# Transformer block with grouped attention, state-space branch and gated feed-forward

A Trainium2 kernel in Tile, and a series of changes to it. Each change is traced through the code, then its result is given.

The kernel runs one block over 512 tokens of width 1024: an RMS norm, grouped attention and a state-space branch, a gated merge, an output projection and a convolved, gated feed-forward. Weights stream in the order of `pieces`: `make_piece` loads `raw` by DMA, ScalarE copies it to `hi` as F32R, VectorE writes the remainder to `lo`, and each of the three tags has three slots. Each product with a weight is summed in PSUM from three matmul passes, hi by high, hi by low and lo by high. Generators in `sides`, advanced by `tick()`, weave norms, attention chains and state-space steps between the matmuls. `manual_schedule` keeps TensorE, ScalarE and VectorE in written order, and semaphores between engines come from tracked reads and writes of tiles.

## The inputs

The reference program's inputs, by name, type and shape:

~~~text
x: float32 [1, 512, 1024]
norm1_g: float32 [1, 1024]
w_in: float32 [1, 1024, 12832]
ssd_conv_w: float32 [1, 4, 4096]
ssd_conv_b: float32 [1, 4096]
dt_bias: float32 [1, 32]
a_log: float32 [1, 32]
d_skip: float32 [1, 32]
ssd_norm_g: float32 [1, 2048]
w_ssd_proj: float32 [1, 2048, 1024]
q_norm_g: float32 [1, 64]
k_norm_g: float32 [1, 64]
w_attn_proj: float32 [1, 512, 1024]
w_out: float32 [1, 1024, 1024]
norm2_g: float32 [1, 1024]
w_up: float32 [1, 1024, 5632]
ffn_conv_w: float32 [1, 3, 5632]
ffn_conv_b: float32 [1, 5632]
w_down: float32 [1, 2816, 1024]
~~~

## The kernel

This version passes the check below.

~~~python
from contextlib import ExitStack
import concourse.bass as bass
import concourse.tile as tile
from concourse import mybir
from concourse.masks import make_identity
from concourse._compat import with_exitstack
F32 = mybir.dt.float32
F32R = mybir.dt.float32r
AF = mybir.ActivationFunctionType
ALU = mybir.AluOpType
AX = mybir.AxisListType
PSUM = bass.MemoryType.PSUM
DRAM = bass.MemoryType.DRAM
P = 128
S = 512
NT = S // P
D = 1024
KD = D // P
EPS = 1e-6
NEG = -1.0e30
LAG = 2
ORDERED = lambda E: {E.PE, E.Activation, E.DVE}
Z0, XS0, B0, C0, DT0 = 0, 2048, 4096, 5120, 6144
Q0, K0, V0, GS0, GA0 = 6176, 7712, 9248, 10784, 11808
DFF = 2816
NF = DFF // P
@with_exitstack
def kernel_body(
    ctx: ExitStack,
    tc: tile.TileContext,
    x, norm1_g, w_in, ssd_conv_w, ssd_conv_b, dt_bias, a_log, d_skip, ssd_norm_g,
    w_ssd_proj, q_norm_g, k_norm_g, w_attn_proj, w_out, norm2_g, w_up,
    ffn_conv_w, ffn_conv_b, w_down, out,
):
    nc = tc.nc
    x, out = x[0], out[0]
    w_in, w_ssd_proj, w_attn_proj, w_out, w_up, w_down = (
        w[0] for w in (w_in, w_ssd_proj, w_attn_proj, w_out, w_up, w_down))
    def stt(o, a, s, b, op0, op1):
        nc.vector.scalar_tensor_tensor(o, a, s, b, op0=op0, op1=op1)
    def pool(name, side="left", bufs=1):
        return tc.tile_pool(name=name, bufs=bufs, side=side, reuse_waits="tile")
    cp = ctx.enter_context(pool("const"))
    wp = ctx.enter_context(pool("weights"))
    pp = ctx.enter_context(tc.tile_pool(name="psum", bufs=1, space=PSUM))
    dp = ctx.enter_context(tc.tile_pool(name="dram", bufs=1, space=DRAM))
    def bank(tag, name):
        return pp.tile([P, 512], F32, tag=tag, name=name, bufs={"mm": 4, "tr": 2, "aux": 2}[tag])
    def chan_piece(w, c0, n, k0=0, nk=KD):
        return w[k0 * P:(k0 + nk) * P, c0:c0 + n].rearrange("(k p) c -> p k c", p=P)
    pieces = []
    for g in range(3):
        for c0 in (V0, Q0, K0):
            pieces += [chan_piece(w_in, c0 + g * 512, 512, k, 2) for k in range(0, KD, 2)]
    for g in range(8):
        pieces += [chan_piece(w_in, c, P) for c in (
            B0 + g * P, C0 + g * P, XS0 + g * 256, XS0 + g * 256 + P, Z0 + g * 256, Z0 + g * 256 + P)]
    pieces += [chan_piece(w_in, c0 + m * P, P) for c0 in (GS0, GA0) for m in range(KD)]
    pieces += [chan_piece(w_attn_proj, m * 256, 256, 0, 4) for m in range(4)]
    pieces += [chan_piece(w_ssd_proj, m * 512, 512, k, 2) for m in range(2) for k in range(0, 16, 2)]
    pieces += [chan_piece(w_out, n * 512, 512, k, 2) for n in range(2) for k in range(0, KD, 2)]
    pieces += [chan_piece(w_up, i * DFF + m * P, P) for m in range(NF) for i in range(2)]
    pieces += [chan_piece(w_down, n * 512, 512, k, 2) for n in range(2) for k in range(0, NF, 2)]
    made = []
    used = [0]
    def make_piece():
        n = len(made)
        if n == len(pieces):
            return
        src = pieces[n]
        shape = [P, src.shape[1], src.shape[2]]
        raw = wp.tile(shape, F32, tag="raw", name=f"raw{n}", bufs=3)
        nc.sync.dma_start(raw, src)
        hi = wp.tile(shape, F32R, tag="whi", name=f"whi{n}", bufs=3)
        lo = wp.tile(shape, F32R, tag="wlo", name=f"wlo{n}", bufs=3)
        nc.scalar.copy(hi, raw)
        nc.vector.tensor_sub(lo, raw, hi.bitcast(F32))
        made.append((hi, lo))
    def next_piece(ahead=1):
        i = used[0]
        used[0] += 1
        while len(made) < min(i + 1 + ahead, len(pieces)):
            make_piece()
        return made[i]
    sides = []
    def tick():
        for s in list(sides):
            if s[1] > 0:
                s[1] -= 1
                continue
            try:
                s[1] = (next(s[0]) or 1) - 1
            except StopIteration:
                sides.remove(s)
    def start(gen, wait=0):
        sides.append([gen, wait])
    def finish():
        while sides:
            tick()
    def mm_chan(ps, w, xh, xl, c=0, n=P, nk=KD, t0=0, nt=S, ticks=True):
        hi, lo = w
        i, total = 0, 3 * nk
        for a, b in ((hi, xh), (hi, xl), (lo, xh)):
            for k in range(nk):
                nc.tensor.matmul(ps[:, t0:t0 + nt], a[:, k, c:c + n], b[:, k, t0:t0 + nt],
                                 start=(i == 0), stop=(i == total - 1))
                i += 1
                if ticks and i == 12 and total > 12:
                    tick()
    ET = mybir.EngineType
    ctx.enter_context(tc.manual_schedule(engines=ORDERED(ET)))
    ident = cp.tile([P, P], F32, tag="ident", name="ident")
    make_identity(nc, ident)
    ones = cp.tile([P, P], F32, tag="ones", name="ones")
    nc.vector.memset(ones, 1.0)
    nhalf = cp.tile([P, 1], F32, tag="nhalf", name="nhalf")
    nc.vector.memset(nhalf, -0.5)
    epsb = cp.tile([P, 1], F32, tag="epsb", name="epsb")
    nc.vector.memset(epsb, EPS)
    triu = cp.tile([P, P], F32, tag="triu", name="triu")
    nc.gpsimd.affine_select(out=triu, in_=ones, pattern=[[1, P]], compare_op=ALU.is_ge,
                            fill=0.0, base=0, channel_multiplier=-1)
    tril = cp.tile([P, P], F32, tag="tril", name="tril")
    nc.gpsimd.affine_select(out=tril, in_=ones, pattern=[[-1, P]], compare_op=ALU.is_ge,
                            fill=0.0, base=0, channel_multiplier=1)
    sc = cp.tile([P, 368], F32, tag="sc", name="sc")
    CW, CB, GS, FB, FW = 0, 128, 168, 192, 236
    qkg = cp.tile([P, 2], F32, tag="qkg", name="qkg")
    dsk = cp.tile([P, 16], F32, tag="dsk", name="dsk")
    acs = cp.tile([P, NT, 32], F32, tag="acs", name="acs")
    dtt = cp.tile([P, NT, 32], F32, tag="dtt", name="dtt")
    dtd = cp.tile([P, NT, 32], F32, tag="dtd", name="dtd")
    cdec = cp.tile([P, NT, 32], F32, tag="cdec", name="cdec")
    wdh = cp.tile([P, KD, 32], F32R, tag="wdh", name="wdh")
    wdl = cp.tile([P, KD, 32], F32R, tag="wdl", name="wdl")
    scr_a = dp.tile([32, S], F32, tag="scr_a", name="scr_a")
    scr_e = dp.tile([32, S], F32, tag="scr_e", name="scr_e")
    stat = dp.tile([S, 3, 16], F32, tag="stat", name="stat")
    scr_v = dp.tile([8, S], F32, tag="scr_v", name="scr_v")
    scr_r = dp.tile([8, S], F32, tag="scr_r", name="scr_r")
    scr_f = dp.tile([24, S], F32, tag="scr_f", name="scr_f")
    comb_cm = pool("comb")
    comb = comb_cm.__enter__()
    hT_cm = pool("hT")
    hT = hT_cm.__enter__()
    hh = hT.tile([P, KD, S], F32R, tag="hh", name="hh")
    hl = hT.tile([P, KD, S], F32R, tag="hl", name="hl")
    ap_cm = pool("attn_out", side="right")
    ap = ap_cm.__enter__()
    ah = ap.tile([P, 4, S], F32R, tag="ah", name="ah")
    al = ap.tile([P, 4, S], F32R, tag="al", name="al")
    yp_cm = pool("ssd_y", side="right")
    yp = yp_cm.__enter__()
    ysb = yp.tile([P, 16, S], F32, tag="ysb", name="ysb")
    def wide(b):
        return ysb[:, b:b + 2, :].rearrange("p a b -> p (a b)")
    def rstd(ss, rs, n):
        nc.vector.tensor_scalar(ss, ss, 1.0 / n, EPS, op0=ALU.mult, op1=ALU.add)
        nc.gpsimd.tensor_tensor(rs, ss, nhalf.broadcast_to(tuple(ss.shape)) if ss.shape[1] > 1 else nhalf, op=ALU.pow)
    def transpose_split(hn, t, name, oh, ol):
        for half in range(2):
            ps = bank("tr", f"tr_{name}{t}_{half}")
            for k in range(4):
                kk = half * 4 + k
                nc.tensor.transpose(ps[:, k * P:(k + 1) * P], hn[:, kk * P:(kk + 1) * P], ident)
            p3 = ps.rearrange("p (k t) -> p k t", k=4)
            o = (slice(None), slice(half * 4, half * 4 + 4), slice(t * P, (t + 1) * P))
            nc.scalar.copy(oh[o], p3)
            nc.vector.tensor_sub(ol[o], p3, oh[o].bitcast(F32))
    gbr = ysb[0:1, 14:16, :].rearrange("p a b -> p (a b)")
    nc.sync.dma_start(wide(0), x[0:P, :])
    nc.sync.dma_start(gbr, norm1_g)
    nc.sync.dma_start(wide(2), x[P:2 * P, :])
    make_piece()
    for t in range(2, NT):
        nc.sync.dma_start(wide(2 * t), x[t * P:(t + 1) * P, :])
    gb1 = []
    for i in range(2):
        ps = bank("aux", f"ps_gb{i}")
        nc.tensor.matmul(ps, ones[0:1, :], gbr[:, i * 512:(i + 1) * 512], start=True, stop=True)
        gb1.append(ps)
    for t in range(NT):
        xt, hn = wide(2 * t), wide(8 + 2 * (t % 2))
        ss = cp.tile([P, 1], F32, tag="ss", name=f"ss_{t}", bufs=4)
        rs = cp.tile([P, 1], F32, tag="rs", name=f"rs_{t}", bufs=4)
        nc.scalar.activation(wide(12), xt, AF.Square, accum_out=ss)
        rstd(ss, rs, D)
        for i in range(2):
            c = slice(i * 512, (i + 1) * 512)
            stt(hn[:, c], xt[:, c], rs, gb1[i], ALU.mult, ALU.mult)
        transpose_split(hn, t, "x", hh, hl)
    def params():
        r1, r2, r3, r4 = (ysb[:n, 12, i * P:(i + 1) * P] for i, n in enumerate((128, 108, 88, 44)))
        nc.sync.dma_start(r1, ssd_conv_w[0].rearrange("k (b p) -> (k b) p", p=P))
        o = 0
        for v, n in ((ssd_conv_b, 32), (norm1_g, 8), (ssd_norm_g, 16), (norm2_g, 8), (ffn_conv_b, 44)):
            nc.sync.dma_start(r2[o:o + n, :], v[0].rearrange("(b p) -> b p", p=P))
            o += n
        nc.sync.dma_start(r3, ffn_conv_w[0, 0:2].rearrange("k (b p) -> (k b) p", p=P))
        nc.sync.dma_start(r4, ffn_conv_w[0, 2].rearrange("(b p) -> b p", p=P))
        for j, v in enumerate((q_norm_g, k_norm_g)):
            for i in range(2):
                nc.sync.dma_start(qkg[i * 64:(i + 1) * 64, j:j + 1], v[0].unsqueeze(1))
        nc.vector.tensor_scalar(qkg[:, 0:1], qkg[:, 0:1], 0.125, None, op0=ALU.mult)
        for i in range(2):
            nc.sync.dma_start(dsk[i * 64:(i + 1) * 64, :],
                              d_skip[0].rearrange("(b i) -> i b", i=2)[i].partition_broadcast(64))
        yield 3
        ps = bank("tr", "ps_sc")
        o = 0
        for r, n in ((r1, 128), (r2, 108), (r3, 88), (r4, 44)):
            nc.tensor.transpose(ps[:, o:o + n], r, ident[:n, :n])
            o += n
        nc.vector.tensor_copy(sc, ps[:, :368])
    def time_steps():
        def small(i):
            return ysb[:, 13, i * P:(i + 1) * P] if i < 4 else ysb[:, 15, (i - 4) * P:(i - 3) * P]
        wdt = ysb[:, 14, 0:256].rearrange("p (k c) -> p k c", k=KD)
        nc.sync.dma_start(wdt, chan_piece(w_in, DT0, 32))
        dtb = cp.tile([32, 1], F32, tag="dtb", name="dtb")
        nc.sync.dma_start(dtb, dt_bias[0].unsqueeze(1))
        abc = cp.tile([P, 32], F32, tag="abc", name="abc")
        nc.sync.dma_start(abc, a_log[0].partition_broadcast(P))
        yield 2
        nc.scalar.copy(wdh, wdt)
        nc.vector.tensor_sub(wdl, wdt, wdh.bitcast(F32))
        nc.scalar.activation(abc, abc, AF.Exp)
        yield 1
        ps = bank("aux", "ps_dt")
        mm_chan(ps[:32, :], (wdh, wdl), hh, hl, n=32, ticks=False)
        dtr = ysb[0:32, 12, :]
        nc.scalar.activation(dtr, ps[:32, :], AF.Identity, bias=dtb, scale=1.0)
        yield 1
        ps = bank("aux", "ps_dtT")
        for c in range(NT):
            nc.tensor.transpose(ps[:, c * 32:(c + 1) * 32], dtr[:, c * P:(c + 1) * P], ident[:32, :32])
        v, e, r, s_, s2, h = (small(i) for i in range(6))
        nc.vector.tensor_copy(v, ps[:, :P])
        stt(e, v, -1.0, v, ALU.mult, ALU.max)
        nc.scalar.activation(e, e, AF.Exp, scale=-1.0)
        yield 1
        nc.vector.tensor_scalar(r, e, 2.0, None, op0=ALU.add)
        nc.vector.reciprocal(r, r)
        nc.vector.tensor_mul(s_, e, r)
        nc.vector.tensor_mul(s2, s_, s_)
        nc.vector.tensor_scalar(h, s2, 1.0 / 17, None, op0=ALU.mult)
        yield 1
        for d in (15, 13, 11, 9, 7, 5, 3):
            stt(h, h, 1.0 / d, s2, ALU.add, ALU.mult)
        stt(h, h, 1.0, s_, ALU.add, ALU.mult)
        yield 1
        nc.vector.tensor_scalar(v, v, 0.0, None, op0=ALU.max)
        dt2 = dtt.rearrange("p c h -> p (c h)")
        stt(dt2, h, 2.0, v, ALU.mult, ALU.add)
        av = small(6)
        stt(av.rearrange("p (c h) -> p c h", c=NT), dtt, -1.0, abc.unsqueeze(1).broadcast_to((P, NT, 32)),
            ALU.mult, ALU.mult)
        yield 1
        ps = bank("aux", "ps_acs")
        nc.tensor.matmul(ps[:, 0:P], triu, av, start=True, stop=True)
        nc.tensor.matmul(ps[:, P:2 * P], ones, av, start=True, stop=True)
        acs2 = acs.rearrange("p c h -> p (c h)")
        nc.vector.tensor_copy(acs2, ps[:, 0:P])
        nc.scalar.activation(cdec.rearrange("p c h -> p (c h)"), ps[:, P:2 * P], AF.Exp)
        dd, ea = small(1), small(2)
        nc.vector.tensor_sub(dd, ps[:, P:2 * P], acs2)
        nc.vector.tensor_scalar(dd, dd, 0.0, None, op0=ALU.min)
        nc.scalar.activation(dd, dd, AF.Exp)
        nc.vector.tensor_mul(dtd.rearrange("p c h -> p (c h)"), dt2, dd)
        nc.scalar.activation(ea, acs2, AF.Exp)
        yield 2
        ps = bank("aux", "ps_acsT")
        nc.tensor.transpose(ps[:, 0:P], acs2, ident)
        nc.tensor.transpose(ps[:, P:2 * P], ea, ident)
        at = ysb[:, 14, 256:512].rearrange("p (j l) -> p j l", j=2)
        nc.vector.tensor_copy(at, ps[:, :2 * P].rearrange("p (j l) -> p j l", j=2))
        for j, scr in enumerate((scr_a, scr_e)):
            for c in range(NT):
                nc.sync.dma_start(scr[:, c * P:(c + 1) * P], at[c * 32:(c + 1) * 32, j, :])
    start(params())
    start(time_steps(), 6)
    aa_cm = pool("attn_a", side="right")
    aa = aa_cm.__enter__()
    ab_cm = pool("attn_b", side="right")
    ab = ab_cm.__enter__()
    mneg = aa.tile([P, 3, P], F32, tag="mneg", name="mneg")
    for j, src in enumerate((triu, tril)):
        nc.vector.tensor_scalar(mneg[:, j, :], src, -NEG, NEG, op0=ALU.mult, op1=ALU.add)
    res4 = aa.tile([P, 4], F32, tag="res4", name="res4")
    nc.vector.reduce_sum(res4, ident.rearrange("p (a b) -> p b a", b=4), axis=AX.X)
    nc.vector.tensor_mul(mneg[:, 2, :].rearrange("p (a b) -> p a b", b=4),
                         tril.rearrange("p (a b) -> p a b", b=4),
                         res4.unsqueeze(1).broadcast_to((P, 32, 4)))
    nc.vector.tensor_scalar(mneg[:, 2, :], mneg[:, 2, :], -NEG, NEG, op0=ALU.mult, op1=ALU.add)
    kz = aa.tile([P, 4, 2, S], F32, tag="kz", name="kz")
    nc.gpsimd.memset(kz[64:128, :, 0, :], 0.0)
    nc.gpsimd.memset(kz[0:64, :, 1, :], 0.0)
    vts = [(aa, ab)[i].tile([P, NT, 512], F32, tag=f"vt{i}", name=f"vt{i}") for i in range(2)]
    qts = [(aa, ab)[i].tile([P, 4, S], F32, tag=f"qt{i}", name=f"qt{i}") for i in range(2)]
    sts = [comb.tile([P, NT, 2, 8], F32, tag=f"st{g}", name=f"st{g}") for g in range(3)]
    def tok(g, k, b, h):
        if g == 0:
            return h[:, k, b * P:(b + 1) * P]
        return h[:, k, :].rearrange("p (i q) -> p q i", q=4)[:, b, :]
    def proj_tok(g, name, fin):
        pss = [bank("mm", f"ps_{name}{b}") for b in range(NT)]
        for kq in range(4):
            hi, lo = next_piece()
            for b in range(NT):
                for j, (w, xx) in enumerate(((hi, hh), (hi, hl), (lo, hh))):
                    for k in range(2):
                        nc.tensor.matmul(pss[b], tok(g, kq * 2 + k, b, xx), w[:, k, :],
                                         start=(kq == 0 and j == 0 and k == 0),
                                         stop=(kq == 3 and j == 2 and k == 1))
                if kq == 3:
                    fin(b, pss[b])
                if b % 2:
                    tick()
    def norm_heads(which, g, b, ps):
        nm = f"{which}_{g}_{b}"
        qr = ab.tile([P, 512], F32, tag="qr", name=f"qr{nm}", bufs=4)
        nc.scalar.copy(qr, ps)
        sq = ab.tile([P, 512], F32, tag="qsq", name=f"qsq{nm}", bufs=1)
        nc.scalar.activation(sq, qr, AF.Square)
        ss = ab.tile([P, 8], F32, tag="qss", name=f"qss{nm}", bufs=4)
        nc.vector.reduce_sum(ss, sq.rearrange("p (h d) -> p h d", h=8), axis=AX.X)
        rs = ab.tile([P, 8], F32, tag="qrs", name=f"qrs{nm}", bufs=4)
        rstd(ss, rs, 64)
        def later():
            q3 = qr.rearrange("p (h d) -> p h d", h=8)
            nc.vector.tensor_mul(q3, q3, rs.unsqueeze(2).broadcast_to((P, 8, 64)))
            yield 1
            ps = bank("tr", f"ps_tq{nm}")
            for j in range(4):
                nc.tensor.transpose(ps[:, j * P:(j + 1) * P], qr[:, j * P:(j + 1) * P], ident)
            p3 = ps.rearrange("p (j t) -> p j t", j=4)
            bs = slice(b * P, (b + 1) * P)
            if which == 0:
                nc.scalar.activation(qts[g % 2][:, :, bs], p3, AF.Copy, scale=qkg[:, 0:1])
            else:
                nc.scalar.activation(kz[0:64, :, 0, bs], p3[0:64], AF.Copy, scale=qkg[0:64, 1:2])
                nc.vector.tensor_scalar(kz[64:128, :, 1, bs], p3[64:128], qkg[64:128, 1:2], None, op0=ALU.mult)
        start(later(), 1)
    pv = {}
    def chain(g, j, b, nb):
        nm = f"{g}_{j}_{b}"
        qt, vt, st = qts[g % 2], vts[g % 2], sts[g]
        nk = 2 if (g == 0 and b > 0) else 1
        n = nk * P
        k0 = (b - nk + 1) * P
        w = nb * 2 * n
        ps = bank("aux", f"ps_s{nm}")
        for i in range(nb):
            nc.tensor.matmul(ps[:, i * 2 * n:(i + 1) * 2 * n], qt[:, j, (b + i) * P:(b + i + 1) * P],
                             kz[:, j, :, k0 + i * P:k0 + i * P + n], start=True, stop=True)
        s = aa.tile([P, 512], F32, tag="s", name=f"s{nm}", bufs=3)
        s3 = s[:, :w].rearrange("p (r k) -> p r k", k=n)
        mk = mneg[:, 2] if g == 2 else mneg[:, 2 - nk:2].rearrange("p a k -> p (a k)")
        nc.vector.tensor_add(s3, ps[:, :w].rearrange("p (r k) -> p r k", k=n),
                             mk.unsqueeze(1).broadcast_to((P, 2 * nb, n)))
        top = aa.tile([P, 4], F32, tag="top", name=f"top{nm}", bufs=3)
        nc.vector.reduce_max(top[:, :2 * nb], s3, axis=AX.X)
        neg = aa.tile([P, 4], F32, tag="neg", name=f"neg{nm}", bufs=3)
        nc.vector.tensor_scalar(neg[:, :2 * nb], top[:, :2 * nb], -1.0, None, op0=ALU.mult)
        nc.vector.tensor_copy(st[:, b:b + nb, 0, 2 * j:2 * j + 2],
                              top[:, :2 * nb].rearrange("p (b h) -> p b h", h=2))
        for i in range(nb):
            for h in range(2):
                nc.scalar.activation(s3[:, 2 * i + h], s3[:, 2 * i + h], AF.Exp, bias=neg[:, 2 * i + h:2 * i + h + 1],
                                     accum_out=st[:, b + i, 1, 2 * j + h:2 * j + h + 1])
        yield LAG
        pst = bank("tr", f"ps_pt{nm}")
        for o in range(0, w, P):
            nc.tensor.transpose(pst[:, o:o + P], s[:, o:o + P], ident)
        pt = aa.tile([P, 512], F32, tag="pt", name=f"pt{nm}", bufs=2)
        if b % 2:
            nc.scalar.copy(pt[:, :w], pst[:, :w])
        else:
            nc.vector.tensor_copy(pt[:, :w], pst[:, :w])
        yield 1
        if b == 0:
            pv[g, j] = bank("aux", f"ps_pv{g}_{j}")
        pso = pv[g, j]
        for i in range(nb):
            for h in range(2):
                for kb in range(nk):
                    o = ((i * 2 + h) * nk + kb) * P
                    nc.tensor.matmul(pso[h * 64:(h + 1) * 64, (b + i) * P:(b + i + 1) * P],
                                     vt[:, b + i - nk + 1 + kb, (2 * j + h) * 64:(2 * j + h + 1) * 64],
                                     pt[:, o:o + P], start=(kb == 0), stop=(kb == nk - 1))
        if b + nb == NT:
            o = ysb[:, 4 + 4 * g + j, :]
            if g == 0:
                nc.vector.tensor_copy(o, pso)
            else:
                nc.vector.tensor_copy(o.rearrange("p (i q) -> p q i", q=4), pso.rearrange("p (q i) -> p q i", q=4))
            if j == 3:
                for c in range(NT):
                    dst = (stat[c * P:(c + 1) * P, g, :] if g == 0 else
                           stat.rearrange("(i q) g s -> q i g s", q=4)[c, :, g, :])
                    nc.sync.dma_start(dst, st[:, c].rearrange("p a h -> p (a h)"))
                if g == 2:
                    start(combine(), 1)
    def launch(g):
        nb = 1 if g == 0 else 2
        for j in range(4):
            for b in range(0, NT, nb):
                start(chain(g, j, b, nb))
                yield 1
    def combine():
        st = comb.tile([P, NT, 3, 2, 8], F32, tag="cst", name="cst")
        nc.sync.dma_start(st, stat.rearrange("(t p) g (a h) -> p t g a h", p=P, a=2))
        yield 2
        mx = comb.tile([P, NT, 8], F32, tag="mx", name="mx")
        nc.vector.tensor_max(mx, st[:, :, 0, 0, :], st[:, :, 1, 0, :])
        nc.vector.tensor_max(mx, mx, st[:, :, 2, 0, :])
        f = comb.tile([P, NT, 3, 8], F32, tag="f", name="f")
        for g in range(3):
            nc.vector.tensor_sub(f[:, :, g, :], st[:, :, g, 0, :], mx)
        nc.scalar.activation(f, f, AF.Exp)
        den = comb.tile([P, NT, 8], F32, tag="den", name="den")
        tmp = comb.tile([P, NT, 3, 8], F32, tag="tmp", name="tmp")
        for g in range(3):
            nc.vector.tensor_mul(tmp[:, :, g, :], f[:, :, g, :], st[:, :, g, 1, :])
        nc.vector.tensor_add(den, tmp[:, :, 0, :], tmp[:, :, 1, :])
        nc.vector.tensor_add(den, den, tmp[:, :, 2, :])
        nc.vector.reciprocal(den, den)
        for g in range(3):
            nc.vector.tensor_mul(f[:, :, g, :], f[:, :, g, :], den)
        yield 1
        ps = bank("tr", "ps_fT")
        for t in range(NT):
            nc.tensor.transpose(ps[:24, t * P:(t + 1) * P], f[:, t].rearrange("p g h -> p (g h)"), ident)
        ft = comb.tile([24, S], F32, tag="ft", name="ft")
        nc.vector.tensor_copy(ft, ps[:24, :])
        nc.sync.dma_start(scr_f, ft)
        yield 2
        fbs = {}
        def load(j, g):
            fbs[j, g] = comb.tile([P, S], F32, tag="fb", name=f"fb{j}_{g}", bufs=3)
            for i in range(2):
                r = g * 8 + 2 * j + i
                nc.sync.dma_start(fbs[j, g][i * 64:(i + 1) * 64, :], scr_f[r, :].partition_broadcast(64))
        for g in range(3):
            load(0, g)
        yield 2
        for j in range(4):
            acc = ysb[:, 4 + j, :]
            for g in range(3):
                num = ysb[:, 4 + 4 * g + j, :]
                nc.vector.tensor_mul(num, num, fbs[j, g])
                if g > 0:
                    nc.vector.tensor_add(acc, acc, num)
                if j < 3:
                    load(j + 1, g)
            nc.scalar.copy(ah[:, j, :], acc)
            yield 1
            nc.vector.tensor_sub(al[:, j, :], acc, ah[:, j, :].bitcast(F32))
            yield 1
    for g in range(3):
        proj_tok(g, f"v{g}_", lambda b, ps: nc.scalar.copy(vts[g % 2][:, b, :], ps))
        for which in (0, 1):
            proj_tok(g, f"qk{which}{g}_", lambda b, ps: norm_heads(which, g, b, ps))
        start(launch(g), 4)
    sa_cm = pool("ssd_a")
    late = {}
    def conv4(ps, blk, acc):
        nc.scalar.activation(acc, ps, AF.Identity, bias=sc[:, CB + blk:CB + blk + 1],
                             scale=sc[:, CW + 96 + blk:CW + 97 + blk])
        for sh in (1, 2, 3):
            i = CW + (3 - sh) * 32 + blk
            stt(acc[:, sh:], ps[:, :S - sh], sc[:, i:i + 1], acc[:, sh:], ALU.mult, ALU.add)
    decay = {}
    def load_decay(g):
        if g < 8:
            hs = slice(4 * g, 4 * g + 4)
            bc = late["b"].tile([P, 4, S], F32, tag="bc", name=f"bc_{g}", bufs=2)
            nc.sync.dma_start(bc, scr_a[hs, :].partition_broadcast(P))
            eb = late["b"].tile([P, 2, S], F32, tag="eb", name=f"eb_{g}", bufs=2)
            for i in range(2):
                nc.sync.dma_start(eb[i * 64:(i + 1) * 64],
                                  scr_e[hs, :].rearrange("(b i) l -> i b l", i=2)[i].partition_broadcast(64))
            decay[g] = bc, eb
    def ssd_side(g, bct, xst, zs, at):
        sp = late["b"]
        def T(tag, shape, bufs=1):
            return sp.tile(shape, F32, tag=tag, name=f"{tag}_{g}", bufs=bufs)
        hs = slice(4 * g, 4 * g + 4)
        mt, eb = decay[g]
        m4 = mt.rearrange("p h (c l) -> p h c l", c=NT)
        nc.vector.tensor_sub(m4, acs[:, :, hs].rearrange("p c h -> p h c").unsqueeze(3).broadcast_to((P, 4, NT, P)), m4)
        yield 1
        nc.scalar.activation(mt, mt, AF.Relu)
        nc.scalar.activation(mt, mt, AF.Exp, scale=-1.0)
        yield at["cb"]
        cbm = T("cbm", [P, NT, P])
        ps = bank("aux", f"ps_cb{g}")
        for c in range(NT):
            cs = slice(c * P, (c + 1) * P)
            nc.tensor.matmul(ps[:, cs], bct[:, 0, cs], bct[:, 1, cs], start=True, stop=True)
        nc.vector.tensor_mul(cbm, ps.rearrange("p (c l) -> p c l", c=NT),
                             triu.unsqueeze(1).broadcast_to((P, NT, P)))
        btok = T("btok", [P, 3, P])
        ps = bank("tr", f"ps_bt{g}")
        for c in range(3):
            nc.tensor.transpose(ps[:, c * P:(c + 1) * P], bct[:, 0, c * P:(c + 1) * P], ident)
        nc.scalar.copy(btok.rearrange("p c n -> p (c n)"), ps[:, :3 * P])
        yield 1
        nc.vector.tensor_mul(m4, m4, cbm.unsqueeze(1).broadcast_to((P, 4, NT, P)))
        yield at["x"]
        xdt = T("xdt", [P, NT, 4, 64])
        xdc = T("xdc", [P, 3, 4, 64])
        for hf in range(2):
            ps = bank("tr", f"ps_xt{g}_{hf}")
            for c in range(2):
                for j in range(2):
                    o = c * 256 + j * P
                    t0 = (2 * hf + c) * P
                    nc.tensor.transpose(ps[:, o:o + P], xst[:, j, t0:t0 + P], ident)
            p4 = ps.rearrange("p (c h d) -> p c h d", c=2, h=4)
            cc = slice(2 * hf, 2 * hf + 2)
            nc.vector.tensor_mul(xdt[:, cc], p4, dtt[:, cc, hs].unsqueeze(3).broadcast_to((P, 2, 4, 64)))
            n = 2 - hf
            cc = slice(2 * hf, 2 * hf + n)
            nc.vector.tensor_mul(xdc[:, cc], p4[:, :n], dtd[:, cc, hs].unsqueeze(3).broadcast_to((P, n, 4, 64)))
            yield 1
        prev = T("prev", [P, 3, 4, 64])
        for c in range(3):
            ps = bank("aux", f"ps_st{g}_{c}")
            nc.tensor.matmul(ps[:, :256], btok[:, c, :], xdc[:, c].rearrange("p h d -> p (h d)"),
                             start=True, stop=True)
            p3 = ps[:, :256].rearrange("p (h d) -> p h d", h=4)
            if c == 0:
                nc.vector.tensor_copy(prev[:, 0], p3)
            else:
                nc.vector.tensor_mul(prev[:, c], prev[:, c - 1],
                                     cdec[:, c, hs].unsqueeze(2).broadcast_to((P, 4, 64)))
                nc.vector.tensor_add(prev[:, c], prev[:, c], p3)
        yield at["y"]
        sq = T("sq", [P, 2, S])
        for j in range(2):
            b = 2 * g + j
            y = ysb[:, b, :]
            psy = bank("aux", f"ps_y{g}_{j}")
            for c in range(NT):
                cs = slice(c * P, (c + 1) * P)
                for i in range(2):
                    nc.tensor.matmul(psy[i * 64:(i + 1) * 64, cs], xdt[:, c, 2 * j + i, :],
                                     mt[:, 2 * j + i, cs], start=True, stop=True)
            pso = bank("aux", f"ps_o{g}_{j}")
            for c in range(1, NT):
                cs = slice(c * P, (c + 1) * P)
                nc.tensor.matmul(pso[:, cs], prev[:, c - 1, 2 * j:2 * j + 2, :].rearrange("p h d -> p (h d)"),
                                 bct[:, 1, cs], start=True, stop=True)
            stt(y, xst[:, j, :], dsk[:, b:b + 1], psy, ALU.mult, ALU.add)
            nc.vector.tensor_mul(sq[:, j, P:], pso[:, P:], eb[:, j, P:])
            nc.vector.tensor_add(y[:, P:], y[:, P:], sq[:, j, P:])
            nc.vector.tensor_mul(y, y, zs[:, j, :])
            nc.scalar.activation(sq[:, j, :], y, AF.Square)
            yield 2 - j
        load_decay(g + 2)
        nc.gpsimd.tensor_add(sq[:, 0, :], sq[:, 0, :], sq[:, 1, :])
        yield 2
        ps = bank("aux", f"ps_n{g}")
        nc.tensor.matmul(ps[0:1, :], ones[:, 0:1], sq[:, 0, :], start=True, stop=True)
        vv = T("vv", [1, S])
        nc.scalar.activation(vv, ps[0:1, :], AF.Identity, bias=epsb[0:1], scale=1.0 / 256)
        nc.sync.dma_start(scr_v[g], vv)
        yield 2
        rv = T("rv", [P, NT], 2)
        nc.sync.dma_start(rv, scr_v[g].rearrange("(p c) -> p c", c=NT))
        yield 2
        nc.gpsimd.tensor_tensor(rv, rv, nhalf.broadcast_to((P, NT)), op=ALU.pow)
        nc.sync.dma_start(scr_r[g].rearrange("(p c) -> p c", c=NT), rv)
    def silus(*tiles):
        for o in tiles:
            nc.scalar.activation(o, o, AF.Silu)
        yield 1
    normal = {"cb": 5, "x": 2, "y": 2}
    tiles = {}
    def branch_tiles(g):
        tiles[g] = [late["a"].tile([P, 2, S], F32, tag=t, name=f"{t}_{g}", bufs=2) for t in ("bct", "xst", "zs")]
    for g in range(8):
        if g > 0:
            branch_tiles(g)
        if g > 1:
            side = ssd_side(g, *tiles[g], normal if g > 2 else {"cb": 1, "x": 1, "y": 2})
            start(side, 0 if g > 2 else 6)
        banks = []
        for i in range(6):
            w = next_piece()
            banks.append(bank("mm", f"ps_ssd{g}_{i}"))
            mm_chan(banks[i], w, hh, hl)
            if (g, i) == (0, 1):
                ab_cm.__exit__(None, None, None)
                late["a"] = sa_cm.__enter__()
                branch_tiles(0)
            if (g, i) != (0, 0):
                bct, xst, zs = tiles[g]
                for k in ((0, 1) if (g, i) == (0, 1) else (i,)):
                    if k < 2:
                        conv4(banks[k], 16 + 8 * k + g, bct[:, k, :])
                    elif k < 4:
                        conv4(banks[k], 2 * g + k - 2, xst[:, k - 2, :])
                    else:
                        nc.scalar.copy(zs[:, k - 4, :], banks[k])
            if i % 2 and g > 0:
                start(silus(tiles[g][i // 2]), 1)
            tick()
            if (g, i) == (1, 1):
                assert not any(s[0].__name__ in ("chain", "launch") for s in sides)
                aa_cm.__exit__(None, None, None)
                sb_cm = pool("ssd_b", side="right")
                late["b"] = sb_cm.__enter__()
                load_decay(0)
                load_decay(1)
                start(ssd_side(0, *tiles[0], {"cb": 1, "x": 1, "y": 1}), 1)
                start(ssd_side(1, *tiles[1], {"cb": 5, "x": 2, "y": 1}), 2)
                start(silus(*tiles[0]), 1)
    def gate(m, o):
        w = next_piece()
        ps = bank("mm", f"ps_gate{m}")
        mm_chan(ps, w, hh, hl)
        nc.scalar.activation(o, ps, AF.Sigmoid)
        tick()
    early = [late["a"].tile([P, 2, S], F32, tag=t, name=f"{t}_gate", bufs=2) for t in ("bct", "xst", "zs")]
    for m in range(6):
        gate(m, early[m // 2][:, m % 2, :])
    finish()
    sb_cm.__exit__(None, None, None)
    gp_cm = pool("gates", side="right")
    gp = gp_cm.__enter__()
    gt = gp.tile([P, 16, S], F32, tag="gt", name="gt")
    for i in range(3):
        nc.gpsimd.tensor_copy(gt[:, 2 * i:2 * i + 2, :], early[i])
    sa_cm.__exit__(None, None, None)
    for m in range(6, 16):
        if m < 14:
            g = m - 6
            rr = gp.tile([P, S], F32, tag="rr", name=f"rr{g}", bufs=2)
            nc.sync.dma_start(rr, scr_r[g].partition_broadcast(P))
            for b in (2 * g, 2 * g + 1):
                stt(ysb[:, b, :], ysb[:, b, :], sc[:, GS + b:GS + b + 1], rr, ALU.mult, ALU.mult)
        gate(m, gt[:, m, :])
    for m2 in range(4):
        w = next_piece()
        for j in range(2):
            m = 2 * m2 + j
            ps = bank("mm", f"ps_ap{m}")
            mm_chan(ps, w, ah, al, c=j * P, nk=4)
            nc.vector.tensor_mul(gt[:, 8 + m, :], gt[:, 8 + m, :], ps)
    hT_cm.__exit__(None, None, None)
    comb_cm.__exit__(None, None, None)
    mp_cm = pool("merged")
    mp = mp_cm.__enter__()
    mh = mp.tile([P, KD, S], F32R, tag="mh", name="mh")
    ml = mp.tile([P, KD, S], F32R, tag="ml", name="ml")
    with pool("ysplit") as sp:
        splits = {}
        def split_y(n):
            if n not in splits and n < 16:
                splits[n] = []
                for k in range(2):
                    b = (n % 8) * 2 + k
                    yh = sp.tile([P, S], F32R, tag="yh", name=f"yh{n}_{k}", bufs=6)
                    yl = sp.tile([P, S], F32R, tag="yl", name=f"yl{n}_{k}", bufs=6)
                    nc.scalar.copy(yh, ysb[:, b, :])
                    nc.vector.tensor_sub(yl, ysb[:, b, :], yh.bitcast(F32))
                    splits[n].append((yh, yl))
            return splits.get(n)
        for m4 in range(2):
            pss = [bank("mm", f"ps_sp{m4}_{j}") for j in range(4)]
            for k2 in range(8):
                hi, lo = next_piece()
                ys = split_y(8 * m4 + k2)
                split_y(8 * m4 + k2 + 1)
                for j in range(4):
                    cs = slice(j * P, (j + 1) * P)
                    for i, (w, xi) in enumerate(((hi, 0), (hi, 1), (lo, 0))):
                        for k in range(2):
                            nc.tensor.matmul(pss[j], w[:, k, cs], ys[k][xi],
                                             start=(k2 == 0 and i == 0 and k == 0),
                                             stop=(k2 == 7 and i == 2 and k == 1))
            for j in range(4):
                m = m4 * 4 + j
                nc.vector.tensor_mul(gt[:, m, :], gt[:, m, :], pss[j])
                nc.vector.tensor_add(gt[:, m, :], gt[:, m, :], gt[:, 8 + m, :])
                nc.scalar.copy(mh[:, m, :], gt[:, m, :])
                nc.vector.tensor_sub(ml[:, m, :], gt[:, m, :], mh[:, m, :].bitcast(F32))
    gp_cm.__exit__(None, None, None)
    yp_cm.__exit__(None, None, None)
    ap_cm.__exit__(None, None, None)
    x1_cm = pool("x1", side="right")
    x1p = x1_cm.__enter__()
    x1 = x1p.tile([P, NT, D], F32, tag="x1", name="x1")
    h2h = x1p.tile([P, KD, S], F32R, tag="h2h", name="h2h")
    h2l = x1p.tile([P, KD, S], F32R, tag="h2l", name="h2l")
    nc.sync.dma_start(x1, x.rearrange("(t p) d -> p t d", p=P))
    def mm_tok(xh, xl, nk, name, fin, last):
        pss = [bank("mm", f"ps_{name}{b}") for b in range(NT)]
        def part(b, k0, w):
            for j, (ww, xx) in enumerate(((w[0], xh), (w[0], xl), (w[1], xh))):
                for k in range(2):
                    nc.tensor.matmul(pss[b], xx[:, k0 + k, b * P:(b + 1) * P], ww[:, k, :],
                                     start=(k0 == 0 and j == 0 and k == 0),
                                     stop=(k0 == nk - 2 and j == 2 and k == 1))
        for k0 in range(0, nk - 2 * last, 2):
            w = next_piece()
            for b in range(NT):
                part(b, k0, w)
        ws = [next_piece() for _ in range(last)]
        for b in range(NT):
            for i, w in enumerate(ws):
                part(b, nk - 2 * last + 2 * i, w)
            fin(b, pss[b])
            tick()
    np_cm = pool("norm2", side="right")
    n2 = np_cm.__enter__()
    gb2 = n2.tile([P, D], F32, tag="gb2", name="gb2")
    nc.sync.dma_start(gb2, norm2_g[0].partition_broadcast(P))
    sums = n2.tile([P, NT, 2], F32, tag="sums", name="sums")
    def add_x1(nh):
        def fin(b, ps):
            cs = slice(nh * 512, (nh + 1) * 512)
            xb = x1[:, b, :]
            nc.vector.tensor_add(xb[:, cs], xb[:, cs], ps)
            junk = n2.tile([P, 512], F32, tag="junk", name=f"junk{nh}_{b}", bufs=2)
            nc.scalar.activation(junk, xb[:, cs], AF.Square, accum_out=sums[:, b, nh:nh + 1])
            if nh == 0:
                return
            ss = n2.tile([P, 1], F32, tag="ss2", name=f"ss2_{b}", bufs=4)
            rs = n2.tile([P, 1], F32, tag="rs2", name=f"rs2_{b}", bufs=4)
            nc.vector.tensor_add(ss, sums[:, b, 0:1], sums[:, b, 1:2])
            rstd(ss, rs, D)
            hn = n2.tile([P, D], F32, tag="hn", name=f"hn{b}", bufs=2)
            for i in range(2):
                c = slice(i * 512, (i + 1) * 512)
                stt(hn[:, c], xb[:, c], rs, gb2[:, c], ALU.mult, ALU.mult)
            def later():
                yield 1
                transpose_split(hn, b, "h", h2h, h2l)
            start(later(), 1)
        return fin
    mm_tok(mh, ml, KD, "wo0_", add_x1(0), 1)
    mm_tok(mh, ml, KD, "wo1_", add_x1(1), 2)
    ff_cm = pool("ffn")
    act_cm = pool("act")
    def conv3(ps, blk, name):
        acc = late["f"].tile([P, S], F32, tag="facc", name=f"facc{name}", bufs=3)
        nc.scalar.activation(acc, ps, AF.Identity, bias=sc[:, FB + blk:FB + blk + 1],
                             scale=sc[:, FW + 88 + blk:FW + 89 + blk])
        for sh in (1, 2):
            i = FW + (2 - sh) * 44 + blk
            stt(acc[:, sh:], ps[:, :S - sh], sc[:, i:i + 1], acc[:, sh:], ALU.mult, ALU.add)
        return acc
    for m in range(NF):
        ws = [next_piece(), next_piece()] if m == 0 else None
        blocks = [bank("mm", f"ps_u{m}_{i}") for i in range(2)]
        if m == 0:
            for half in range(2):
                for i in range(2):
                    mm_chan(blocks[i], ws[i], h2h, h2l, t0=half * 256, nt=256, ticks=False)
                    if half == 0:
                        tick()
                        tick()
            assert not sides
            np_cm.__exit__(None, None, None)
            mp_cm.__exit__(None, None, None)
            late["f"] = ff_cm.__enter__()
            late["act"] = act_cm.__enter__()
            act_h = late["act"].tile([P, NF, S], F32R, tag="acth", name="acth")
            act_l = late["act"].tile([P, NF, S], F32R, tag="actl", name="actl")
        for i in range(2):
            if m > 0:
                mm_chan(blocks[i], next_piece(), h2h, h2l)
            acc = conv3(blocks[i], m + NF * i, f"{m}_{i}")
            if i == 0:
                nc.scalar.activation(acc, acc, AF.Silu)
                gate_acc = acc
            else:
                nc.vector.tensor_mul(acc, acc, gate_acc)
                nc.scalar.copy(act_h[:, m, :], acc)
                nc.vector.tensor_sub(act_l[:, m, :], acc, act_h[:, m, :].bitcast(F32))
    def store(nh):
        def fin(b, ps):
            cs = slice(nh * 512, (nh + 1) * 512)
            nc.vector.tensor_add(x1[:, b, cs], x1[:, b, cs], ps)
            nc.sync.dma_start(out[b * P:(b + 1) * P, cs], x1[:, b, cs])
        return fin
    for nh in range(2):
        mm_tok(act_h, act_l, NF, f"wd{nh}_", store(nh), 2)
    act_cm.__exit__(None, None, None)
    ff_cm.__exit__(None, None, None)
    x1_cm.__exit__(None, None, None)
_INS = ['x', 'norm1_g', 'w_in', 'ssd_conv_w', 'ssd_conv_b', 'dt_bias', 'a_log', 'd_skip', 'ssd_norm_g',
        'w_ssd_proj', 'q_norm_g', 'k_norm_g', 'w_attn_proj', 'w_out', 'norm2_g', 'w_up',
        'ffn_conv_w', 'ffn_conv_b', 'w_down']
_OUTS = [((1, 512, 1024), 'float32')]
def kernel(**inputs):
    import numpy as _np
    import concourse.bacc as _bacc
    import concourse.tile as _tile
    from concourse import mybir as _mybir
    from concourse.bass_utils import run_bass_kernel_spmd as _run
    nc = _bacc.Bacc("TRN2", target_bir_lowering=False, num_devices=1)
    arrays, args = {}, []
    for name in _INS:
        a = _np.ascontiguousarray(inputs[name])
        arrays[f"in_{name}_dram"] = a
        args.append(nc.dram_tensor(f"in_{name}_dram", a.shape, _mybir.dt.from_np(a.dtype), kind="ExternalInput").ap())
    for i, (shape, dtype) in enumerate(_OUTS):
        dt = _mybir.dt.from_np(_np.dtype(dtype))
        args.append(nc.dram_tensor(f"out_{i}_dram", shape, dt, kind="ExternalOutput").ap())
    with _tile.TileContext(nc) as tc:
        kernel_body(tc, *args)
    r = _run(nc, [arrays], core_ids=[0])
    return r.results[0]["out_0_dram"]
~~~

## The check

Each version is built for the chip and then run in the instruction-level simulator with its race detector on. The run must end, and the outputs must be finite and agree with the reference within bounds. A version can fail by a data race (a PSUM bank conflict among them), a semaphore race, a deadlock, NaN or inf, wrong values, a read of memory that it has not written, or a refusal by the build. The simulator fills memory that was never written with NaN and refuses most reads of bytes that still belong to an earlier tile. Tile gives a tile its slot at its first write; tiles of one tag take their slots in the order in which the code first writes them, while other ready work may be reordered; a deadlock over slots is found when the kernel is built.

## Change 1, to the kernel above

This one passes the check and is taken as given; a later change starts from it.

~~~diff
--- before.py
+++ after.py
@@ -754,7 +754,7 @@
             stt(acc[:, sh:], ps[:, :S - sh], sc[:, i:i + 1], acc[:, sh:], ALU.mult, ALU.add)
         return acc
     for m in range(NF):
-        ws = [next_piece(), next_piece()] if m == 0 else None
+        ws = [next_piece(2), next_piece(1)] if m == 0 else None
         blocks = [bank("mm", f"ps_u{m}_{i}") for i in range(2)]
         if m == 0:
             for half in range(2):
~~~

## Change 2, to the kernel above

~~~diff
--- before.py
+++ after.py
@@ -76,7 +76,7 @@
         nc.scalar.copy(hi, raw)
         nc.vector.tensor_sub(lo, raw, hi.bitcast(F32))
         made.append((hi, lo))
-    def next_piece(ahead=1):
+    def next_piece(ahead=2):
         i = used[0]
         used[0] += 1
         while len(made) < min(i + 1 + ahead, len(pieces)):
@@ -179,7 +179,7 @@
         ps = bank("aux", f"ps_gb{i}")
         nc.tensor.matmul(ps, ones[0:1, :], gbr[:, i * 512:(i + 1) * 512], start=True, stop=True)
         gb1.append(ps)
-    for t in range(NT):
+    def first_norm(t):
         xt, hn = wide(2 * t), wide(8 + 2 * (t % 2))
         ss = cp.tile([P, 1], F32, tag="ss", name=f"ss_{t}", bufs=4)
         rs = cp.tile([P, 1], F32, tag="rs", name=f"rs_{t}", bufs=4)
@@ -188,7 +188,8 @@
         for i in range(2):
             c = slice(i * 512, (i + 1) * 512)
             stt(hn[:, c], xt[:, c], rs, gb1[i], ALU.mult, ALU.mult)
-        transpose_split(hn, t, "x", hh, hl)
+    def first_tokens(t):
+        transpose_split(wide(8 + 2 * (t % 2)), t, "x", hh, hl)
     def params():
         r1, r2, r3, r4 = (ysb[:n, 12, i * P:(i + 1) * P] for i, n in enumerate((128, 108, 88, 44)))
         nc.sync.dma_start(r1, ssd_conv_w[0].rearrange("k (b p) -> (k b) p", p=P))
@@ -302,11 +303,13 @@
         if g == 0:
             return h[:, k, b * P:(b + 1) * P]
         return h[:, k, :].rearrange("p (i q) -> p q i", q=4)[:, b, :]
-    def proj_tok(g, name, fin):
+    def proj_tok(g, name, fin, before=None):
         pss = [bank("mm", f"ps_{name}{b}") for b in range(NT)]
         for kq in range(4):
             hi, lo = next_piece()
             for b in range(NT):
+                if g == 0 and kq == 0 and before:
+                    before(b)
                 for j, (w, xx) in enumerate(((hi, hh), (hi, hl), (lo, hh))):
                     for k in range(2):
                         nc.tensor.matmul(pss[b], tok(g, kq * 2 + k, b, xx), w[:, k, :],
@@ -457,8 +460,15 @@
             yield 1
             nc.vector.tensor_sub(al[:, j, :], acc, ah[:, j, :].bitcast(F32))
             yield 1
+    def before_v(b):
+        if b == 0:
+            first_norm(0)
+            first_norm(1)
+        first_tokens(b)
+        if b + 2 < NT:
+            first_norm(b + 2)
     for g in range(3):
-        proj_tok(g, f"v{g}_", lambda b, ps: nc.scalar.copy(vts[g % 2][:, b, :], ps))
+        proj_tok(g, f"v{g}_", lambda b, ps: nc.scalar.copy(vts[g % 2][:, b, :], ps), before_v)
         for which in (0, 1):
             proj_tok(g, f"qk{which}{g}_", lambda b, ps: norm_heads(which, g, b, ps))
         start(launch(g), 4)
~~~

The change raises `next_piece`'s default lookahead to two and moves the opening normalisation and transposes into `before_v`, called from the first `proj_tok`. Two things are to be checked: whether `first_norm` and `first_tokens` finish with their rows of `ysb` before `params` and `time_steps` write there, and whether every piece made while `ws` is filled finds a slot of `whi` and `wlo` not awaiting later matmuls.

At `kq == 0`, `before_v` emits norms 0 and 1, tokens 0 and norm 2 for `b == 0`, then tokens 1 and norm 3. The first `tick()` follows `b == 1`, so `params` writes row 12 after the last write of `wide(12)`; tokens 2 and 3 read only rows 8 to 11. `time_steps` waits six ticks. `ysb` is in order.

In the `wo1_` call, `ws` takes pieces 126 and 127. The first `next_piece()` makes up to 128, the second 129: four pieces, three slots. ScalarE's `nc.scalar.copy(hi, raw)` for 129 waits for 126, last read by matmuls at `b == 3`. Each `fin(b)` starts `later()` with wait 1, so the tick after `b == 2` puts block 0's transposes on TensorE ahead of those matmuls. The transposes need `hn`, `rs`, `sums` and so block 0's `AF.Square`, which ScalarE holds behind the copy for 129. ScalarE's queue is strict FIFO (the Trainium skill, "PSUM — Partial Sum Buffer"), so the circle closes.

The pair of `next_piece()` at `m == 0` over-asks too, with 131, but stands later in written order.

Verdict: it deadlocks.

Result: the version deadlocked.

~~~text
DeadlockException: Deadlock detected!
Tile whi129_6772 (needed by I-6774, InstTensorCopy from kernel.py::76) is waiting for a slot of tag 'whi' of pool 'weights' (bufs=3); all of that tag's slots are held by whi126_6706, whi127_6736, whi128_6766.
Tile raw132_7058 (needed by I-7059, InstDMACopy from kernel.py::73) is waiting for a slot of tag 'raw' of pool 'weights' (bufs=3); all of that tag's slots are held by raw129_6770, raw130_6896, raw131_6902.
If the tiles on a line above must be live at the same time, raise bufs= for their tag or give some of them another tag.
  line 824, in kernel: with _tile.TileContext(nc) as tc:
~~~

## Change 3, on top of change 1

~~~diff
--- before.py
+++ after.py
@@ -76,7 +76,7 @@
         nc.scalar.copy(hi, raw)
         nc.vector.tensor_sub(lo, raw, hi.bitcast(F32))
         made.append((hi, lo))
-    def next_piece(ahead=1):
+    def next_piece(ahead=2):
         i = used[0]
         used[0] += 1
         while len(made) < min(i + 1 + ahead, len(pieces)):
@@ -179,7 +179,7 @@
         ps = bank("aux", f"ps_gb{i}")
         nc.tensor.matmul(ps, ones[0:1, :], gbr[:, i * 512:(i + 1) * 512], start=True, stop=True)
         gb1.append(ps)
-    for t in range(NT):
+    def first_norm(t):
         xt, hn = wide(2 * t), wide(8 + 2 * (t % 2))
         ss = cp.tile([P, 1], F32, tag="ss", name=f"ss_{t}", bufs=4)
         rs = cp.tile([P, 1], F32, tag="rs", name=f"rs_{t}", bufs=4)
@@ -188,7 +188,8 @@
         for i in range(2):
             c = slice(i * 512, (i + 1) * 512)
             stt(hn[:, c], xt[:, c], rs, gb1[i], ALU.mult, ALU.mult)
-        transpose_split(hn, t, "x", hh, hl)
+    def first_tokens(t):
+        transpose_split(wide(8 + 2 * (t % 2)), t, "x", hh, hl)
     def params():
         r1, r2, r3, r4 = (ysb[:n, 12, i * P:(i + 1) * P] for i, n in enumerate((128, 108, 88, 44)))
         nc.sync.dma_start(r1, ssd_conv_w[0].rearrange("k (b p) -> (k b) p", p=P))
@@ -302,11 +303,13 @@
         if g == 0:
             return h[:, k, b * P:(b + 1) * P]
         return h[:, k, :].rearrange("p (i q) -> p q i", q=4)[:, b, :]
-    def proj_tok(g, name, fin):
+    def proj_tok(g, name, fin, before=None):
         pss = [bank("mm", f"ps_{name}{b}") for b in range(NT)]
         for kq in range(4):
             hi, lo = next_piece()
             for b in range(NT):
+                if g == 0 and kq == 0 and before:
+                    before(b)
                 for j, (w, xx) in enumerate(((hi, hh), (hi, hl), (lo, hh))):
                     for k in range(2):
                         nc.tensor.matmul(pss[b], tok(g, kq * 2 + k, b, xx), w[:, k, :],
@@ -457,8 +460,15 @@
             yield 1
             nc.vector.tensor_sub(al[:, j, :], acc, ah[:, j, :].bitcast(F32))
             yield 1
+    def before_v(b):
+        if b == 0:
+            first_norm(0)
+            first_norm(1)
+        first_tokens(b)
+        if b + 2 < NT:
+            first_norm(b + 2)
     for g in range(3):
-        proj_tok(g, f"v{g}_", lambda b, ps: nc.scalar.copy(vts[g % 2][:, b, :], ps))
+        proj_tok(g, f"v{g}_", lambda b, ps: nc.scalar.copy(vts[g % 2][:, b, :], ps), before_v)
         for which in (0, 1):
             proj_tok(g, f"qk{which}{g}_", lambda b, ps: norm_heads(which, g, b, ps))
         start(launch(g), 4)
@@ -708,7 +718,7 @@
             w = next_piece()
             for b in range(NT):
                 part(b, k0, w)
-        ws = [next_piece() for _ in range(last)]
+        ws = [next_piece(2 - i) for i in range(last)]
         for b in range(NT):
             for i, w in enumerate(ws):
                 part(b, nk - 2 * last + 2 * i, w)
~~~

The change raises `next_piece`'s default lookahead to two, sets explicit lookaheads in `mm_tok`, and moves the opening normalisation and transposes into `before_v`, called from the first `proj_tok`. Two things are to be checked: whether each new piece finds a slot of `whi` and `wlo` whose matmuls are already issued, and whether each token block of `hh` and `hl` is written before its matmuls read it.

For piece i, `next_piece()` makes pieces up to i+2, and i+2 takes the slot of i-1. In `proj_tok`, `gate`, the ssd loop, the `m2` and `m4` loops, the `k0` loop of `mm_tok` and the feed-forward at `m > 0`, the matmuls of i-1 are written before the call for i. In `wo1_`, `next_piece(2 - i)` asks 2 for piece 126, making 128 in the slot of 125, then 1 for 127, making nothing. At `m == 0` the version it starts from has `next_piece(2), next_piece(1)`: 129 and 130 take the slots of 126 and 127, and the second call makes nothing. Each `nc.scalar.copy(hi, raw)` waits only for matmuls written earlier, so no circle forms.

`before_v(b)` stands ahead of block b's matmuls at `kq == 0`. Norms 0 and 1 are emitted at `b == 0`, norms 2 and 3 right after tokens 0 and 1, so each `first_norm` precedes its `first_tokens`. `first_tokens(b)` writes columns `slice(t * P, (t + 1) * P)` for all eight k, and `tok` with `g == 0` reads `h[:, k, b * P:(b + 1) * P]`, the same block. `time_steps` starts at the seventh tick, in `kq == 3`, with all four blocks written.

Verdict: it passes the check.

Result: the version passed the check.

## Change 4, on top of change 3

~~~diff
--- before.py
+++ after.py
@@ -76,7 +76,7 @@
         nc.scalar.copy(hi, raw)
         nc.vector.tensor_sub(lo, raw, hi.bitcast(F32))
         made.append((hi, lo))
-    def next_piece(ahead=2):
+    def next_piece(ahead=1):
         i = used[0]
         used[0] += 1
         while len(made) < min(i + 1 + ahead, len(pieces)):
@@ -718,7 +718,7 @@
             w = next_piece()
             for b in range(NT):
                 part(b, k0, w)
-        ws = [next_piece(2 - i) for i in range(last)]
+        ws = [next_piece() for _ in range(last)]
         for b in range(NT):
             for i, w in enumerate(ws):
                 part(b, nk - 2 * last + 2 * i, w)
@@ -764,7 +764,7 @@
             stt(acc[:, sh:], ps[:, :S - sh], sc[:, i:i + 1], acc[:, sh:], ALU.mult, ALU.add)
         return acc
     for m in range(NF):
-        ws = [next_piece(2), next_piece(1)] if m == 0 else None
+        ws = [next_piece(), next_piece()] if m == 0 else None
         blocks = [bank("mm", f"ps_u{m}_{i}") for i in range(2)]
         if m == 0:
             for half in range(2):
~~~

The change returns `next_piece`'s default lookahead to one and drops the explicit lookaheads in `mm_tok` and at `m == 0`, leaving `before_v` in place. Two things are to be checked: whether `first_norm(b + 2)` overwrites its half of `wide(8)` and `wide(10)` only after `first_tokens(b)` has read it, and whether the pieces made for `ws` fit the three slots of `whi` and `wlo`.

`first_norm(t)` writes `wide(8 + 2 * (t % 2))` through `stt` on VectorE, and `first_tokens(t)` reads the same half through transposes on TensorE. In `before_v`, `first_tokens(b)` stands above `first_norm(b + 2)`: tokens 0 read `wide(8)` before norm 2 rewrites it, and tokens 1 read `wide(10)` before norm 3 does. For `b` of 2 and 3 the test `b + 2 < NT` is false. The write after the read is a tracked dependency, so VectorE gets a wait on the transposes.

With lookahead one, `next_piece()` for piece i makes up to i+1. In `wo1_`, the call for 126 reaches 127 and the call for 127 makes 128, so 126, 127 and 128 fill three slots; 128 takes that of 125, whose matmuls are written in the `k0` loop above. At `m == 0`, 129 and 130 take the slots of 126 and 127, whose matmuls end in `wo1_`, leaving 128, 129 and 130 held. In `wd0_`, the calls for 181 and 182 make 182 and 183, in the slots of 179 and 180. Each wait for a slot points to matmuls already written.

Verdict: it passes the check.

Result: the version passed the check.
